# A change to a kernel

A Trainium2 kernel in raw Bass. Each change is traced through the code before it is run; then its result is given, and at the end why.

## The inputs

From the reference program:

~~~python
D_MODEL = 1024
BATCH = 1
SEQ = 128
DEPTH = 1
DEC_BATCH = 1
DEC_SEQ = 256
PAST_LEN = 128
GRID_W = 64
EPS = 1e-6
N_MOD = 6
A_HEADS = 8
A_HEAD_DIM = 64
A_V_DIM = 2 * A_HEAD_DIM
A_QK_W = A_HEADS * 2 * A_HEAD_DIM
A_V_W = A_HEADS * A_V_DIM
Q_BLOCK = 128
ROPE_BASE = 10000.0
S_INNER = 2 * D_MODEL
S_HEADDIM = 64
S_HEADS = S_INNER // S_HEADDIM
S_GROUPS = 4
S_HPG = S_HEADS // S_GROUPS
S_STATE = 128
S_CONV = 3
S_CHUNK = 128
S_CONV_CH = S_INNER + 2 * S_GROUPS * S_STATE
N_EXPERTS = 16
EC_FACTOR = 2
D_FF = 2 * D_MODEL
IN_SIZES = (A_QK_W, A_QK_W, A_V_W, S_INNER, S_CONV_CH, 2 * S_HEADS, 2 * D_MODEL)
IN_SPLIT = tuple(sum(IN_SIZES[:i + 1]) for i in range(len(IN_SIZES) - 1))
IN_WIDTH = sum(IN_SIZES)
kernel_name = 'hybrid_diffattn_ssd_ec_diffusion_step'
~~~

The reference program's inputs, by name, type and shape:

~~~text
x_prompt: float32 [1, 128, 1024]
x_sample: float32 [1, 256, 1024]
cache_k: float32 [1, 1, 128, 8, 128]
cache_v: float32 [1, 1, 128, 8, 128]
state_ssd: float32 [1, 1, 2, 32, 64, 128]
c: float32 [1, 1024]
c_ctx: float32 [1024]
w_ada: float32 [1, 1024, 6144]
b_ada: float32 [1, 6144]
g_pre_mix: float32 [1, 1024]
g_post_mix: float32 [1, 1024]
g_pre_ffn: float32 [1, 1024]
g_post_ffn: float32 [1, 1024]
w_in: float32 [1, 1024, 10304]
lam_q1: float32 [1, 64]
lam_k1: float32 [1, 64]
lam_q2: float32 [1, 64]
lam_k2: float32 [1, 64]
w_subln: float32 [1, 128]
conv_w: float32 [1, 3, 3072]
conv_b: float32 [1, 3072]
dt_bias: float32 [1, 2, 32]
a_log: float32 [1, 2, 32]
d_skip: float32 [1, 32]
w_ssd_norm: float32 [1, 2048]
w_o_attn: float32 [1, 1024, 1024]
w_o_ssd: float32 [1, 2048, 1024]
w_out: float32 [1, 1024, 1024]
w_router: float32 [1, 1024, 16]
w_gate: float32 [1, 16, 1024, 2048]
w_up: float32 [1, 16, 1024, 2048]
w_down: float32 [1, 16, 2048, 1024]
~~~

## The kernel

This version passes the check below. Parts that the changes do not touch are left out, as marked.

~~~python
import math
from contextlib import ExitStack
import numpy as np
import concourse.bass as bass
from concourse import mybir
F32 = mybir.dt.float32
U32 = mybir.dt.uint32
ALU = mybir.AluOpType
ACT = mybir.ActivationFunctionType
AX = mybir.AxisListType
P = 128
NT = 3
NTOK = NT * P
D = 1024
KT = D // P
EPS = 1e-6
CW = 512
A_HEADS, A_HD, A_VD = 8, 64, 128
S_INNER, S_HEADS, S_HD, S_GROUPS, S_STATE = 2048, 32, 64, 4, 128
S_HPG = S_HEADS // S_GROUPS
NE, CAP_P, CAP_S, D_FF = 16, 16, 32, 2048
CAP = CAP_P + CAP_S
HALF = P // 2
GE = 4
# ... lines 25 to 30 left out
FF_SLOTS = 6
C_ID, C_ON, C_TF, C_TB, C_COS, C_SIN, C_IO, C_END = 0, 128, 256, 384, 512, 768, 1024, 1026
HEAD_ORDER = np.arange(P).reshape(2, 2, 2, A_HD // 4).transpose(0, 2, 1, 3).reshape(P)
ADA_ORDER = (0, 2, 1, 3, 4, 5, 6, 7, 8, 9, 10, 11)
V_A, V_B, V_DT, V_AL, V_DS, V_END = 0, 96, 209, 273, 337, 369
def mixer_chunks():
    todo = [(("ada", n), "w_ada", ADA_ORDER[n] * CW, 0, slot) for n, slot in enumerate((0, 1, "a", "b"))]
    ring = [(("x", 4), "w_in", B0, 0), (("x", 5), "w_in", C0, 0)]
    for g in range(S_GROUPS):
# ... lines 40 to 55 stand in the diff
def by_partition(block):
    return block.reshape(KT, P, -1).transpose(1, 0, 2).reshape(P, -1)
def lay_out_small(inputs):
    def col(name):
        return np.asarray(inputs[name], np.float32).reshape(-1, P).T
    def row(name):
# ... lines 62 to 73 left out
def lay_out_weights(inputs):
# ... lines 75 to 80 left out
    gate, up, down = (np.asarray(inputs[n])[0] for n in ("w_gate", "w_up", "w_down"))
# ... lines 82 to 123 left out
        self.eng, self.sem, self.n = eng, sem, 0
# ... lines 125 to 129 left out
def build(nc, t_in, t_out, consts, scratch):
    ctx = ExitStack()
    with ctx:
        arena = ctx.enter_context(nc.sbuf_tensor("arena", [P, 53184], F32))
        psum = ctx.enter_context(nc.psum_tensor("psum", [P, 8, 512], F32))
        sems = {}
        def sem(name):
            if name not in sems:
                sems[name] = ctx.enter_context(nc.semaphore(name))
            return sems[name]
        def at(kib, *shape):
            n = int(np.prod(shape))
            off = int(kib * 256)
            assert off + n <= 53184, (kib, shape)
            v = arena[:, off:off + n]
            if len(shape) == 1:
                return v
            names = "abcd"[:len(shape)]
            return v.rearrange(f"p ({' '.join(names)}) -> p {' '.join(names)}",
                               **{k: s for k, s in zip(names[1:], shape[1:])})
        slots = [at(16 * s, KT, CW) for s in range(FF_SLOTS)]
        slot_pairs = [at(32 * s, 2, KT * CW) for s in range(FF_SLOTS // 2)]
        cst = at(96, C_END)
        ident, tri_f, tri_b = cst[:, C_ID:C_ID + P], cst[:, C_TF:C_TF + P], cst[:, C_TB:C_TB + P]
        ones = cst[:, C_ON:C_ON + P]
# ... lines 155 to 163 left out
        vec_a, vec_b = vecs[:, V_A:V_B], vecs[:, V_B:V_DT]
        dt_bias, a_neg, d_skip = vecs[:, V_DT:V_AL], vecs[:, V_AL:V_DS], vecs[:, V_DS:V_END]
        cond = at(109, KT, 32)
        mod = small(48, 2)
# ... lines 168 to 171 left out
        free_after_ssd = sm[0]
# ... lines 173 to 178 left out
        h1T = at(110, KT, NTOK)
        mergedT = at(122, KT, NTOK)
# ... lines 181 to 205 left out
        gsT = at(192.25, KT, NTOK)
# ... lines 207 to 210 left out
        gaT = at(190, KT, NTOK)
# ... lines 212 to 214 left out
        prob = at(71, 2, 2, NTOK)
        amix = at(77, 2, NTOK)
# ... lines 217 to 223 stand in the diff
        wr, wr_scaled = at(free_after_ssd, KT, NE), at(free_after_ssd + 0.5, 2, KT, NE)
        wr_shift, wr_bias = at(free_after_ssd + 1.5, 2, KT, NE), at(free_after_ssd + 2.5, 2, NE)
        l_bias = at(free_after_ssd + 2.625, 2, NE)
# ... lines 227 to 231 left out
        early_6, early_7a, early_7b = at(178, KT, CW), at(194, 6, CW), at(130, 2, CW)
# ... lines 233 to 242 left out
        sq_out = at(166, D)
        ysq_out = at(162, 2, CW)
# ... lines 245 to 251 stand in the diff
        diag = at(203.75, 2, 4, P)
# ... lines 253 to 259 stand in the diff
        chunk_no = {c[0]: n for n, c in enumerate(MIXER_CHUNKS)}
        chunk_slot = [c[4] for c in MIXER_CHUNKS]
        slot_load = [chunk_slot[:n].count(s_) for n, s_ in enumerate(chunk_slot)]
        last_in_slot = [max([m for m in range(n) if chunk_slot[m] == s_], default=None) for n, s_ in enumerate(chunk_slot)]
        AT = {}
        units = [(g, t) for g in range(S_GROUPS) for t in range(NT)]
        def beside(g, t):
            if g + 1 < S_GROUPS:
                return [[("x", g + 1, 0), ("x", g + 1, 1)], [("x", g + 1, 2), ("x", g + 1, 3), ("z", g + 1, 0)],
                        [("z", g + 1, 1), ("z", g + 1, 2)]][t]
# ... lines 270 to 283 stand in the diff
        beside_experts = {(n // 6, n % 6): p for n, p in enumerate(pieces, 4)}
        n_dispatch = len(beside_experts)
# ... lines 286 to 291 left out
        def place(n):
            if n == 15:
                return "ff_early6", 2, early_6
            s_, count = ((n - 9) % FF_SLOTS, 2) if n < 15 else ((n - 16) % FF_SLOTS, 3)
# ... lines 296 to 306 left out
        def _(pe):
            n_p, n_x, n_f, n_t = [0], [0], [0], [0]
            x_ring = [4, 4, 0]
            AT["chunk_end"] = {}
            def p_written():
                pe.wait_ge(sem("p_free"), n_p[0])
            def x_written():
                pe.wait_ge(sem("x_free"), n_x[0])
            def p_bank(k=1):
                n = n_p[0]
                n_p[0] += k
                if n + k > 4:
                    pe.wait_ge(sem("p_free"), n + k - 4)
                return psum[:, n % 4] if k == 1 else None
            def p_done(mm):
                mm.then_inc(sem("p_ready"), 1)
            def x_bank():
                n = n_x[0]
                n_x[0] += 1
                first, size, since = x_ring
                if n - since >= size:
                    pe.wait_ge(sem("x_free"), n - size + 1)
                return psum[:, first + (n - since) % size]
            def x_ring_is(first, size):
                x_written()
                x_ring[:] = first, size, n_x[0]
            def x_done(mm):
                mm.then_inc(sem("x_ready"), 1)
            def chunk(*key):
                n = chunk_no[key]
                slot = chunk_slot[n]
                pe.wait_ge(sem(f"w_in_slot{slot}"), 16 * (slot_load[n] + 1))
                return weight_slot[slot]
            def chunk_used(key, signal="p_ready", value=None):
                AT["chunk_end"][chunk_no[key]] = (signal, n_p[0] if value is None else value)
            def cm_tile(key, ct, src=None, by_block=False):
                src = h1T if src is None else src
# ... lines 344 to 364 left out
            def ada(n, b):
                w = chunk("ada", n)
                for k in range(KT):
                    q = k % 4
                    mm = pe.matmul(b[32 * q:32 * q + 32, :], cond[:, k, :], w[:, k, :], start=k < 4, stop=k >= 4,
                                   tile_position=(0, 32 * q))
                return mm
            def ada_cm(j):
# ... lines 373 to 382 stand in the diff
                ada_at.append(("p_free", n_p[0]))
            ada_at = []
            AT["ada_x"] = []
# ... lines 386 to 416 left out
            for ts in ((0,), (1, 2)):
                b = p_bank()
                for i, t in enumerate(ts):
                    for k in range(KT):
                        mm = pe.matmul(b[:, i * 64:(i + 1) * 64], h1T[:, k, t * P:(t + 1) * P], dt_w[:, k, :],
                                       start=k == 0, stop=k == KT - 1)
                p_done(mm)
# ... lines 424 to 429 stand in the diff
            for t in range(NT):
                transposes([BC[:, g, TOK[t]:TOK[t] + P] for g in range(4)])
            btm_at = n_x[0]
# ... lines 433 to 487 left out
                        pe.wait_ge(sem("x_free"), btm_at)
# ... lines 489 to 514 left out
                        pe.wait_ge(sem("x_free"), hT1_at)
# ... lines 516 to 524 left out
            pe.wait_ge(sem("x_free"), cm_at[5])
            for j in range(2):
                n0 = n_p[0]
                p_bank(4)
                for k2 in range(2):
# ... lines 530 to 532 left out
                    key = ("o_ssd", 2 * j + k2)
                    w = chunk(*key)
                    for ct in range(4):
# ... lines 536 to 539 left out
                        if k2 == 1:
                            p_done(mm)
                    if k2 == 1:
                        chunk_used(key)
# ... lines 544 to 578 stand in the diff
            assert n_p[0] % 2 == 0
            AT["attn"] = n_p[0]
            pe.wait_ge(sem("p_free"), AT["v"])
# ... lines 582 to 585 left out
            def scores(i):
                h, t = pairs[i]
                k0, kn = (0, P) if t == 0 else (P, NTOK)
# ... lines 589 to 608 left out
            for i in range(NA + 2):
                if i + 1 < NA:
                    if pairs[i + 1][1] == 0:
                        pe.wait_ge(sem("f_free"), ropes[2 * pairs[i + 1][0] + 1])
# ... lines 613 to 622 left out
                if i >= NA:
                    ct = i - NA
# ... lines 625 to 627 left out
                    pe.wait_ge(sem("x_free"), o_at[NA - 4])
                    out_of_attn(ct, range(KT - 1))
                if 1 <= i <= NA:
                    h, t = pairs[i - 1]
                    pe.wait_ge(sem("x_free"), aT_at[i - 1])
# ... lines 633 to 637 left out
                    x_done(mm)
                if 2 <= i <= NA + 1:
# ... lines 640 to 649 stand in the diff
                x_done(pe.matmul(b[:, :], ones, diag[:, n % 2].rearrange("p q r -> p (q r)"), start=True, stop=True))
            AT["oTa"] = n_x[0]
            AT["aT_last"] = aT_at[-1]
            x_ring_is(4, 4)
            for j in range(2):
                for ct in range(4 * j, 4 * j + 4):
                    if ct >= 2:
                        n = n_p[0]
                        p_bank()
# ... lines 659 to 679 left out
                        pe.wait_ge(sem("x_free"), x2_at[t, k // 4])
# ... lines 681 to 684 left out
            def mixer_out(t, j, between={}):
                w_o = chunk("out", j)
                n = 2 * TILES.index(t) + j
                if n >= 4:
                    pe.wait_ge(sem("yg_ready"), n - 3)
# ... lines 690 to 712 left out
            def sample_part(b, q, k):
                for t in (1, 2):
                    mm = pe.matmul(b[:, q * P:(q + 1) * P], x[:, t, k * P:(k + 1) * P], S0_s[:, t - 1, :],
                                   start=t == 1, stop=t == 2)
# ... lines 717 to 726 stand in the diff
            x_to_cm(0, 0)
# ... lines 728 to 734 stand in the diff
            for q in range(2):
                mm = sample_part(first_bank, q, q)
# ... lines 737 to 749 left out
            for half in range(2):
                b = p_bank() if half else x_bank()
                for q in range(4):
# ... lines 753 to 758 stand in the diff
            pe.wait_ge(sem("pads_zero"), 3)
            def piece(kind, n):
                number = piece_no[kind, n]
# ... lines 762 to 792 left out
            def combine(g, half):
# ... lines 794 to 799 left out
                for n, t in enumerate(TILES):
                    bank = combine_banks(g)[half][n]
# ... lines 802 to 807 left out
            def first_expert():
                x_in = xe0[:, :, 0, :]
# ... lines 810 to 815 left out
                for c in range(EC):
# ... lines 817 to 822 left out
                    elif c < 6:
                        pe.wait_ge(sem(f"ff_slot{c}"), 16)
                        w = slots[c]
                    else:
                        name, count, w = place(c)
# ... lines 828 to 834 stand in the diff
                        j, up = (c - 8) // 2, c % 2
                        bank, src, k0 = 5 + j, hT, KT * up
                    opens, closes = c < 8 or not up, c < 8 or up
# ... lines 838 to 851 left out
                    if c < 8:
                        mm.then_inc(sem("gu_ready" if up else "ff_used"), 1)
                        if up and j:
                            h_to_cm(j - 1)
                    else:
                        mm.then_inc(sem(f"d_ready{j}" if up else "ff_used"), 1)
                    if up:
                        piece_after(0, c // 2)
            def unit(m):
                if m >= FIRST_PAIR:
                    p, count = pair_place(m)
                    pe.wait_ge(sem(f"ff_pair{p}"), 16 * count)
                    return slots[2 * p], slots[2 * p + 1]
                for n in (2 * m, 2 * m + 1):
                    name, count, _ = place(n)
                    pe.wait_ge(sem(name), 16 * count)
# ... lines 868 to 975 left out
        def _(sp):
            sp.dma_start(vecs, t_in["vectors"]).then_inc(sem("vec_in"), 16)
            sp.dma_start(x_cm.rearrange("p k n -> p (k n)"), t_in["x_cm"]).then_inc(sem("x_in"), 16)
# ... lines 979 to 987 stand in the diff
                    sp.wait_ge(sem(name), value)
                sp.dma_start(weight_slot[slot].rearrange("p k n -> p (k n)"), mixer_w[n]).then_inc(sem(f"w_in_slot{slot}"), 16)
                if n == chunk_no["x", 4]:
                    sp.dma_start(lam_in.rearrange("p a d -> p (a d)"), t_in["lam"]).then_inc(sem("lam_in"), 16)
                if n == chunk_no["x", 5]:
                    sp.dma_start(dt_w.rearrange("p k n -> p (k n)"), dt_cols).then_inc(sem("dtw_in"), 16)
                    sp.dma_start(cst[:, C_TF:C_END], consts[:, C_TF:C_END]).then_inc(sem("const_rest"), 16)
# ... lines 995 to 997 left out
            def load_early(c, dst, k0, n=None):
                n_ = dst.shape[1]
                n = c if n is None else n
                sp.dma_start(dst.rearrange("p k n -> p (k n)"), expert_w[n // EC, n % EC // 2, :, n % 2, k0 * CW:(k0 + n_) * CW])\
                  .then_inc(sem(f"ff_early{c}"), 16)
            def chunk_used_up(c):
                if c >= 8 and c % 2:
                    sp.wait_ge(sem(f"d_ready{(c - 8) // 2}"), 1)
                elif c % 2:
                    sp.wait_ge(sem("gu_ready"), c // 2 + 1)
                else:
                    sp.wait_ge(sem("ff_used"), c // 2 + 1)
            def unit_used_up(m):
                e, u = divmod(m, 6)
                if e == NE - 1 and u == 2:
                    sp.wait_ge(sem("down_half"), e)
                elif u < 4:
                    sp.wait_ge(sem("up_ready" if u % 2 else "gate_ready"), 2 * e - 1 + u // 2)
                else:
                    sp.wait_ge(sem("down_ready" if u == 5 else "down_half"), e)
            used("o_attn", 0)
            load(0, 0)
            sp.wait_ge(sem("x_ready"), AT["aT_last"])
            load(4, 4)
# ... lines 1022 to 1037 stand in the diff
            load_early(8, early_8b, 4)
            for n in range(9, 15):
# ... lines 1040 to 1049 left out
            for m in range(FIRST_PAIR, 6 * NE):
                p, _ = pair_place(m)
                unit_used_up(m - 3)
                if m < 6 * NE - 3:
                    sp.dma_start(slot_pairs[p], expert_w[m // 6, m % 6]).then_inc(sem(f"ff_pair{p}"), 16)
# ... lines 1055 to 1058 left out
                else:
                    sp.dma_start(slots[2 * p].rearrange("p k n -> p (k n)"), expert_w[m // 6, m % 6, :, 0])\
                      .then_inc(sem(f"ff_pair{p}"), 16)
                    for h in range(2):
                        sp.dma_start(slots[2 * p + 1][:, 4 * h:4 * h + 4].rearrange("p k n -> p (k n)"),
                                     expert_w[m // 6, m % 6, :, 1, 4 * h * CW:4 * (h + 1) * CW])\
                          .then_inc(sem(f"ff_{'last' if m == 6 * NE - 1 else 'mid'}{h}"), 16)
            for n, t in enumerate(TILES[:2]):
                sp.wait_ge(sem("out_ready"), n + 1)
                sp.dma_start(t_out["xs"][0, (t - 1) * P:t * P, :], x[:, t, :]).then_inc(sem("x_stored"), 16)
            for h in range(2):
                sp.wait_ge(sem("out_ready"), NT + h)
                sp.dma_start(t_out["xp"][0][:, h * CW:(h + 1) * CW], x[:, 0, h * CW:(h + 1) * CW]).then_inc(sem("x_stored"), 16)
            sp.wait_ge(sem("x_stored"), 16 * (NT + 1))
# ... lines 1073 to 1086 left out
            pool.wait_ge(sem("x_free"), AT["csT"])
# ... lines 1088 to 1108 left out
                    pool.wait_ge(sem("x_ready"), AT["y"][u - 2])
# ... lines 1110 to 1144 left out
            pool.wait_ge(sem("x_ready"), AT["routed"])
# ... lines 1146 to 1152 left out
        def _(act):
            n_p, n_t, n_c = [0], [0], [0]
            use_of_conv = []
            def p_take():
                n = n_p[0]
                n_p[0] += 1
                act.wait_ge(sem("p_ready"), n + 1)
                return psum[:, n % 4]
            def p_free(ins):
                return ins.then_inc(sem("p_free"), 1)
# ... lines 1163 to 1169 left out
            act.wait_ge(sem("x_in"), 16)
            act.activation(x_sq.rearrange("p k n -> p (k n)"), x_cm.rearrange("p k n -> p (k n)"), ACT.Square)\
               .then_inc(sem("x_sq_ready"), 1)
            def ada(j):
                b = p_take()
                if j >= 2:
                    act.wait_ge(sem("x_ready"), AT["ada_x"][j - 2])
                p_free(act.activation(mod_rows[:, j % 2, :], b[:, :], ACT.Copy))
# ... lines 1178 to 1190 left out
                act.wait_ge(sem("p_free"), n_p[0])
# ... lines 1192 to 1203 left out
                act.wait_ge(sem("p_free"), n)
# ... lines 1205 to 1243 left out
            def distances(u):
                g, t = units[u]
                for d in range(2):
                    n = 2 * u + d
                    act.wait_ge(sem(f"cs_in{n % 4}"), 16 * (n // 4 + 1))
                    for h in range(S_HPG):
                        e_ = ebuf[:, n % 4, h, :]
                        last = act.activation(e_, e_, ACT.Identity, scale=-1.0,
                                              bias=cs[:, t, 32 * d + 8 * g + h:32 * d + 8 * g + h + 1])
                    last.then_inc(sem("d_ready"), 1)
            def decays(u):
# ... lines 1255 to 1257 left out
                act.activation(e_, e_, ACT.Exp, scale=-1.0).then_inc(sem("e_ready"), 1)
                act.wait_ge(sem("x_free"), AT["cb"][u])
                for h in range(S_HPG):
                    last = act.activation(ebuf[:, 2 * (u % 2) + 1, h, :], cbm[:, u % 2, 0, :], ACT.Copy,
                                          scale=dt[:, t, 8 * g + h:8 * g + h + 1])
                last.then_inc(sem("wf_ready"), 1)
# ... lines 1264 to 1276 left out
            for i in range(KT):
                b = p_take()
                if i >= 2:
# ... lines 1280 to 1286 stand in the diff
                act.wait_ge(sem("f_ready"), n_f[0])
                b = psum[:, 4]
                if kind in ("q", "k"):
                    i = n_rope[0]
                    n_rope[0] += 1
                    if i >= 2:
                        act.wait_ge(sem("rope_done"), i - 1)
                    act.activation((qT if kind == "q" else kT)[:, n, 0:P], b[:, 0:P], ACT.Copy)
                    act.activation(rope_raw[:, i % 2, :], b[:, P:NTOK], ACT.Copy).then_inc(sem("f_free"), 1)
                    act.wait_ge(sem("f_free"), n_f[0])
                    for p0 in range(0, P, 32):
                        p1 = p0 ^ 32
# ... lines 1299 to 1310 stand in the diff
                    b = p_take()
                    vb = 0 if t == 0 else t + 1
                    p_free(act.activation(vT[:, vb, j * CW:(j + 1) * CW], b[:, :], ACT.Copy))
# ... lines 1314 to 1325 left out
            for i in range(NA):
                if i + 1 < NA:
# ... lines 1328 to 1335 stand in the diff
                    act.wait_ge(sem("merged_ready"), KT + i - 1)
                p_free(act.activation(proj_tmp[:, i % 2, :], b[:, 0:NTOK], ACT.Copy, scale=0.5))
            def y_square(t, j):
                if t != TILES[0]:
                    act.wait_ge(sem("p_free"), n_p[0] - 1)
# ... lines 1341 to 1352 left out
            act.wait_ge(sem("x_free"), AT["oTa"])
# ... lines 1354 to 1359 left out
            l_exp(1)
# ... lines 1361 to 1368 stand in the diff
                n_ = GE * cap
                for q in range(4):
                    k = 4 * half + q
                    last = act.activation(xe0[:, k, :, o:o + cap], b[:, q * n_:(q + 1) * n_].rearrange("p (e c) -> p e c", c=cap),
# ... lines 1373 to 1379 left out
            def diagonals(n):
# ... lines 1381 to 1383 left out
                for q in range(4):
                    act.activation(diag[:, n % 2, q, :], ident, ACT.Copy,
                                   scale=gpost[:, KT + 4 * j + q, cnd:cnd + 1]).then_inc(sem("diag2_ready"), 1)
            def staged(e, bank, width, c0, qs=(0, 1)):
                i = e % GE
                for q in qs:
                    for dst, lo in ((stage_s, 0), (stage_p, CAP_S)):
                        cp = act.activation(dst[CAP_S * i:CAP_S * (i + 1), c0 + q * width:c0 + (q + 1) * width],
                                            psum[HALF * q + lo:HALF * q + lo + CAP_S, bank, 0:width], ACT.Copy)
                cp.then_inc(sem("stage_written"), 1)
# ... lines 1394 to 1400 stand in the diff
            act.wait_ge(sem("h_done"), 6)
            for e in range(1, NE):
# ... lines 1403 to 1405 left out
                for u in range(2):
# ... lines 1407 to 1409 left out
                    act.activation(sg_wide, psum[:, hidden_banks(e, u)[0], :], ACT.Silu).then_inc(sem("sg_wide_ready"), 1)
# ... lines 1411 to 1426 left out
        def _(dve):
            c = Count(dve, sem("dve_step"))
            n_x, n_t, n_c = [0], [0], [0]
            x_ring = [4, 4, 0]
            z_at = {}
            def x_take():
                n = n_x[0]
                n_x[0] += 1
                dve.wait_ge(sem("x_ready"), n + 1)
                first, size, since = x_ring
                return psum[:, first + (n - since) % size]
            def x_free(ins):
                return ins.then_inc(sem("x_free"), 1)
# ... lines 1440 to 1442 left out
            def x_settle():
                dve.wait_ge(sem("x_free"), n_x[0])
            def wide(v, n):
                return v.unsqueeze(2).broadcast_to([v.shape[0], v.shape[1], n])
# ... lines 1447 to 1465 left out
            for t in range(NT):
                dve.tensor_scalar(rdiag[:, t, :], ident, stat[:, t:t + 1], None, ALU.mult).then_inc(sem("rdiag_ready"), 1)
# ... lines 1468 to 1471 left out
            def ada_cm(s):
                j = ADA_ORDER[s]
                m4 = mod[:, 4 * j:4 * j + 4, :]
                b = x_take()
                parts = b[:, :].rearrange("p (a q r) -> p a r q", a=4, q=4)[:, :, 0:2, :]
# ... lines 1477 to 1482 stand in the diff
                return dve.tensor_copy(dst[:, KT + lo:KT + lo + n, :], mod[:, sh + lo:sh + lo + n, :])
            for half in range(2):
                ada_cm(2 * half)
# ... lines 1486 to 1499 left out
            dve.wait_ge(sem("x_ready"), n_x[0])
            for col in (0, P + 1, PAD + 1):
                last = dve.memset(raw2[:, :, col:col + 1], 0.0)
            last.then_inc(sem("pads_ready"), 1)
# ... lines 1504 to 1520 left out
            def items(todo):
                prev = None
                for it in [*todo, None]:
                    nxt = None
                    if it and it[0] == "x":
# ... lines 1526 to 1528 left out
                        nxt = (conv_out, i, BC[:, 4 * (it[1] - 4) + it[2], :] if it[1] >= 4 else xs[:, it[2], :])
                    elif it and it[0] == "z":
                        nxt = (z_out, it[1], it[2])
# ... lines 1532 to 1537 stand in the diff
            link(dve.tensor_tensor(dt, dt, bias3, ALU.add))
            link(dve.tensor_scalar(cs, dt, -1.0, None, ALU.mult))
# ... lines 1540 to 1551 left out
            link(dve.scalar_tensor_tensor(dt, dt, 0.0, e_cs, ALU.max, ALU.add))
            dve.wait_ge(sem("a_exp"), 1)
# ... lines 1554 to 1559 stand in the diff
            b = x_take()
            x_free(dve.tensor_copy(cs, b[:, 0:NT * 64].rearrange("p (t h) -> p t h", h=64)))
            b = x_take()
# ... lines 1563 to 1567 left out
            dve.wait_ge(sem("x_ready"), n_x[0])
# ... lines 1569 to 1679 left out
            dve.wait_ge(sem("stored"), 32 * S_GROUPS)
            dve.wait_ge(sem("p_free"), AT["gs"])
# ... lines 1682 to 1690 stand in the diff
                i = n_rope[0]
                n_rope[0] += 1
                dst = qT[:, h, P:NTOK] if kind == "q" else kT[:, h, 2 * P:4 * P]
# ... lines 1694 to 1708 left out
            def mix(j):
                n = keys(j)
                dve.wait_ge(sem("p_free"), AT["scores"][j] + 2)
# ... lines 1712 to 1719 left out
            for i in range(NA + 2):
# ... lines 1721 to 1728 left out
                if 1 <= i <= NA:
# ... lines 1730 to 1735 left out
                    dve.tensor_tensor_reduce(out=o_junk, in0=o_sb[:, j % 4, :], in1=o_sb[:, j % 4, :],
                                             scale=1.0 / A_VD, scalar=EPS, op0=ALU.mult, op1=ALU.add,
                                             accum_out=stat[:, 16 + j % 4:17 + j % 4]).then_inc(sem("oms_ready"), 1)
                if 2 <= i <= NA + 1:
# ... lines 1740 to 1747 stand in the diff
                    pw[0] += 1
                    dve.tensor_scalar(o_sb[:, j % 4, :], o_sb[:, j % 4, :], stat[:, 12 + j % 4:13 + j % 4], None, ALU.mult)\
# ... lines 1750 to 1765 left out
                                      None, ALU.mult).then_inc(sem("diag_ready"), 1)
            def merge(i):
                dve.wait_ge(sem("p_free"), AT["attn_end"] + i + 1)
                tv = proj_tmp[:, i % 2, :]
                link(dve.scalar_tensor_tensor(tv, gaT[:, i, :], 1.0, tv, ALU.add, ALU.mult))
                dve.tensor_tensor(mergedT[:, i, :], mergedT[:, i, :], tv, ALU.add).then_inc(sem("merged_ready"), 1)
# ... lines 1772 to 1791 left out
                dve.wait_ge(sem("p_free"), at_)
                cols_ = slice(j * CW, (j + 1) * CW)
                dve.tensor_tensor(y[:, t, cols_], psum[:, (at_ - 1) % 4], Gb[:, min(t, 1), cols_], ALU.mult)\
                   .then_inc(sem("yg_ready"), 1)
            def y_mean(t):
                m = TILES.index(t)
                dve.wait_ge(sem("p_free"), AT["w_out"][2 * m + 1])
# ... lines 1799 to 1803 left out
                dve.wait_ge(sem("yg_ready"), 2 * m + 2)
# ... lines 1805 to 1832 left out
            def columns(dst, experts, o, cap):
                iv = idx_f[0:NE, o:o + cap].unsqueeze(1).broadcast_to([NE, experts, cap])
                dve.tensor_tensor(dst[0:NE, :].rearrange("p (e c) -> p e c", c=cap), iv,
                                  wide(ident[0:NE, 0:experts], cap), ALU.mult).then_inc(sem("idx_ready"), 1)
# ... lines 1837 to 1871 left out
            x_turned(0, 0)
# ... lines 1873 to 1879 stand in the diff
            x_settle()
# ... lines 1881 to 1890 left out
            for k in range(4):
                last = dve.tensor_scalar(xe0[:, k, :, CAP_S:CAP], b[:, k * HALF:(k + 1) * HALF].rearrange("p (e c) -> p e c", c=CAP_P),
# ... lines 1893 to 1903 left out
            def piece(kind, n):
# ... lines 1905 to 1920 left out
                elif kind == "turn" and n < 2:
                    last = dve.tensor_copy(Gt_s[:, 2 * n:2 * n + 2, :].rearrange("p j t -> p (j t)"), b[:, :])
                elif kind == "turn":
                    last = dve.tensor_copy(Gt_p.rearrange("p j t -> p (j t)"), b[:, :])
                elif kind == "xe_s":
                    last = dve.tensor_scalar(xeT[:, n, :, 0:CAP_S], b[:, 0:(NE - GE) * CAP_S].rearrange("p (e c) -> p e c", c=CAP_S),
                                             aff2[:, n, 1:2], aff2[:, KT + n, 1:2], ALU.mult, ALU.add)
                elif kind == "xe_p":
                    m_ = (NE - GE) * CAP_P
                    for q in range(2):
                        k = 2 * n + q
                        last = dve.tensor_scalar(xeT[:, k, :, CAP_S:CAP], b[:, q * m_:(q + 1) * m_].rearrange("p (e c) -> p e c", c=CAP_P),
                                                 aff2[:, k, 0:1], aff2[:, KT + k, 0:1], ALU.mult, ALU.add)
                else:
                    last = dve.tensor_copy(Gb[:, n // 2, (n % 2) * CW:(n % 2 + 1) * CW], b[:, :])
                last.then_inc(sem("piece_free"), 1)
# ... lines 1937 to 1939 left out
            def combined(g, half):
                for n, t in enumerate(TILES):
                    dve.wait_ge(sem("comb_ready"), 6 * g + 3 * half + n + 1)
                    acc = y[:, t, half * CW:(half + 1) * CW]
                    bank = psum[:, combine_banks(g)[half][n], :]
                    if g == 0:
                        dve.tensor_copy(acc, bank).then_inc(sem("comb_done"), 1)
                    else:
                        dve.tensor_tensor(acc, acc, bank, ALU.add).then_inc(sem("comb_done"), 1)
            def first_hidden_to_cm(j):
                dve.wait_ge(sem("hT_psum"), j + 1)
                dve.tensor_copy(hT[:, 4 * j:4 * j + 4, :].rearrange("p (q a) s -> p a q s", a=2),
# ... lines 1952 to 1958 stand in the diff
                piece_after(0, j)
# ... lines 1960 to 2049 left out
~~~

## The check

Each version is built for the chip and then run in the instruction-level simulator with its race detector on. The run must end, and the outputs must be finite and agree with the reference within bounds. A version can fail by a data race, a semaphore race, a deadlock, NaN or inf, wrong values, a read of memory that it has not written, or a refusal by the build. The simulator fills memory that was never written with NaN and refuses most reads of bytes that still belong to an earlier tile.

## Change 1, to the kernel above

~~~diff
--- before.py
+++ after.py
@@ -40,16 +40,16 @@
         ring += [(("x", g), "w_in", X0 + g * CW, 0), (("z", g), "w_in", Z0 + g * CW, 0)]
     ring += [(("g", j), "w_in", GS0 + j * CW, 0) for j in range(2)]
     ring += [(("o_ssd", 2 * j + k), "w_o_ssd", j * CW, k) for j in range(2) for k in range(2)]
-    todo += [(*c, n % 2) for n, c in enumerate(ring)]
+    ring = [(*c, n % 2) for n, c in enumerate(ring)]
     def w_in(kind, j, slot):
         return (kind, j), "w_in", {"q": Q0, "k": K0, "v": V0, "ga": GA0}[kind] + j * CW, 0, slot
-    def ada(n, slot=3):
+    def ada(n, slot):
         return ("ada", n), "w_ada", ADA_ORDER[n] * CW, 0, slot
-    todo += [w_in("v", 0, 2), w_in("v", 1, 3), w_in("q", 0, 0), w_in("k", 0, 1), w_in("ga", 0, 2), ada(4), ada(5)]
-    todo += [w_in("q", 1, 0), ada(6), w_in("k", 1, 1), ada(7), w_in("ga", 1, 2), ada(8), ada(9)]
-    todo += [(("o_attn", 0), "w_o_attn", 0, 0, 0), ada(10)]
+    todo += [*ring[:2], ada(4, "d"), ada(5, "e"), *ring[2:-1]]
+    todo += [ada(6, 2), ada(7, 3), ada(8, "b"), ada(9, "f"), ada(10, "a"), ada(11, "g"), ring[-1]]
+    todo += [w_in("v", 0, 2), w_in("v", 1, 3), w_in("q", 0, 0), w_in("k", 0, 1), w_in("ga", 0, 2)]
+    todo += [w_in("q", 1, 0), w_in("k", 1, 1), w_in("ga", 1, 2), (("o_attn", 0), "w_o_attn", 0, 0, 0)]
     todo += [(("out", 0), "w_out", 0, 0, 2), (("o_attn", 1), "w_o_attn", CW, 0, 3), (("out", 1), "w_out", CW, 0, 1)]
-    todo += [ada(11, "c")]
     return todo
 MIXER_CHUNKS = mixer_chunks()
 EC = 12
@@ -217,7 +217,7 @@
         aT = at(80, 2, NTOK)
         o_sb = at(83, 4, P)
         o_junk = at(85, P)
-        proj_tmp = at(86, 2, NTOK)
+        proj_tmp, ssd_proj = at(86, 2, NTOK), at(free_after_ssd, 2, NTOK)
         x = at(110, NT, D)
         hT = at(122, 16, HALF)
         xe = at(126, KT, HALF)
@@ -245,7 +245,6 @@
         h_sb = at(156, 2, 2 * P)
         sg = at(158, 2, 2 * P)
         h_wide, sg_wide = at(156, CW), at(158, CW)
-        late_row = at(160, CW)
         Gb = at(170, 2, D)
         xeT = at(178, KT, NE - GE, CAP)
         Gt_p, Gt_s = at(196, 4, P), at(198, 4, 2 * P)
@@ -253,7 +252,8 @@
         yg = at(178, NT, D)
         mod_rows = at(89.25, 2, CW)
         weight_slot = {0: slots[0], 1: slots[1], 2: slots[2], 3: slots[3], "a": slots[4], "b": at(134, KT, CW),
-                       "c": early_6}
+                       "d": at(156, KT, CW), "e": at(73, KT, CW), "f": at(176.25, KT, CW), "g": slots[5]}
+        ada_part = at(205.5, CW)
         last_sq = at(32, 2, NT, CW)
         mixer_w, expert_w, dt_cols = t_in["mixer_chunks"], t_in["expert_chunks"], t_in["dt_columns"]
         NM = len(MIXER_CHUNKS)
@@ -270,14 +270,14 @@
             return [[("g", i) for i in range(3)], [("g", i) for i in range(3, 6)], [("g", 6), ("g", 7)]][t]
         pairs = [(h, t) for h in range(A_HEADS) for t in range(NT)]
         NA = len(pairs)
-        middle, ending = {}, {}
+        middle = {}
         for h in range(A_HEADS - 1):
             middle[3 * h], middle[3 * h + 1], middle[3 * h + 2] = ("q", h + 1), ("k", h + 1), ("ga", h)
-            if 1 <= h <= 5:
-                ending[3 * h] = ("ada", 3 + h)
-        middle[NA - 3], middle[NA - 2], middle[NA - 1] = ("ada", 9), ("ga", 7), ("ada", 10)
-        def modulations(i):
-            return [work[i][1] for work in (middle, ending) if i in work and work[i][0] == "ada"]
+        middle[NA - 2] = ("ga", 7)
+        def ada_sums(n):
+            return weight_slot[chunk_slot[chunk_no["ada", n]]][:, 0:2, :]
+        def ada_rows(n):
+            return weight_slot[chunk_slot[chunk_no["ada", n]]][:, 2, :]
         TILES = (1, 2, 0)
         pieces = [("index", "s"), ("index", "p"), ("turn", 0), ("turn", 1), ("turn", 2)]
         pieces += [("xe_s", k) for k in range(KT)] + [("xe_p", n) for n in range(KT // 2)]
@@ -373,10 +373,26 @@
                 pe.wait_ge(sem(ada_at[j][0]), ada_at[j][1])
                 b = x_bank()
                 for ct in range(4):
-                    row = late_row if j == 11 else mod_rows[:, j % 2]
-                    mm = pe.transpose(b[:, ct * P:(ct + 1) * P], row[:, ct * P:(ct + 1) * P], ident)
+                    mm = pe.transpose(b[:, ct * P:(ct + 1) * P], mod_rows[:, j % 2, ct * P:(ct + 1) * P], ident)
                 x_done(mm)
                 AT["ada_x"].append(n_x[0])
+            def ada_summed(n):
+                pe.wait_ge(sem("ada_step"), 16 * (n - 2))
+                b = x_bank()
+                for q in range(4):
+                    mm = pe.matmul(b[32 * q:32 * q + 32, :], ones[:, 0:32], ada_sums(n + q // 2)[:, q % 2, :],
+                                   start=True, stop=True, tile_position=(0, 32 * q))
+                x_done(mm)
+                summed_at[n] = n_x[0]
+            def ada_turned(n):
+                pe.wait_ge(sem("x_free"), summed_at[n])
+                b = x_bank()
+                for ct in range(4):
+                    mm = pe.transpose(b[:, ct * P:(ct + 1) * P], ada_rows(n)[:, ct * P:(ct + 1) * P], ident)
+                x_done(mm)
+                for m in (n, n + 1):
+                    chunk_used(("ada", m), "x_ready", n_x[0])
+            summed_at = {}
             def first_ada(n):
                 p_done(ada(n, p_bank()))
                 chunk_used(("ada", n))
@@ -424,6 +440,9 @@
             AT["dt"] = n_p[0]
             for ct in range(4):
                 cm_tile(("x", 0), ct)
+                if ct == 1:
+                    ada_summed(4)
+            ada_turned(4)
             x_items = {0: n_t[0] + 4}
             n_t[0] += 7
             pe.wait_ge(sem("t_used"), after_bc)
@@ -544,35 +563,39 @@
                     else:
                         mm.then_inc(sem("half_used"), 1)
                         chunk_used(key, "half_used", j + 1)
+                    if j and k2 == 0:
+                        ada_summed(6)
+            ada_turned(6)
+            ada_summed(8)
             fills = []
             def fill(kind, n):
                 if n_f[0]:
                     pe.wait_ge(sem("f_free"), n_f[0])
                 n_f[0] += 1
                 b = psum[:, 4]
-                if kind == "ada":
-                    ada(n, b).then_inc(sem("f_ready"), 1)
-                    chunk_used((kind, n), "f_ready", n_f[0])
-                    ada_at.append(("f_free", n_f[0]))
-                else:
-                    key = (kind, n // 4)
-                    w = chunk(*key)
-                    for k in range(KT):
-                        mm = pe.matmul(b[:, 0:NTOK], w[:, k, n % 4 * P:(n % 4 + 1) * P], h1T[:, k, :],
-                                       start=k == 0, stop=k == KT - 1)
-                    mm.then_inc(sem("f_ready"), 1)
-                    if n % 4 == 3:
-                        chunk_used(key, "f_ready", n_f[0])
+                key = (kind, n // 4)
+                w = chunk(*key)
+                for k in range(KT):
+                    mm = pe.matmul(b[:, 0:NTOK], w[:, k, n % 4 * P:(n % 4 + 1) * P], h1T[:, k, :],
+                                   start=k == 0, stop=k == KT - 1)
+                mm.then_inc(sem("f_ready"), 1)
+                if n % 4 == 3:
+                    chunk_used(key, "f_ready", n_f[0])
                 if kind in ("q", "k"):
                     ropes.append(n_f[0])
                     AT["qk_last"] = n_f[0]
             ropes = []
-            x_ring_is(5, 3)
             AT["v0"] = n_p[0]
             for t in range(NT):
                 tm_tile(("v", 0), t)
+                if t == 0:
+                    ada_turned(8)
+            ada_summed(10)
             for t in range(NT):
                 tm_tile(("v", 1), t)
+                if t == 0:
+                    ada_turned(10)
+                    x_ring_is(5, 3)
                 if t < 2:
                     fill(("q", "k")[t], 0)
             AT["v"] = n_p[0]
@@ -640,10 +663,6 @@
                     pe.wait_ge(sem("on_ready"), i - 1)
                     transposes([o_sb[:, (i - 2) % 4, :]])
                     o_at.append(n_x[0])
-                for n in modulations(i - 1):
-                    ada_cm(n)
-                if i in ending:
-                    fill(*ending[i])
             def spread(n):
                 pe.wait_ge(sem("diag_ready"), 4 * (n + 1))
                 b = x_bank()
@@ -717,10 +736,6 @@
                 return mm
             mixer_out(0, 0, {2: turn_sample, 6: lambda: router(2)})
             mixer_out(0, 1, {2: sample_affinity})
-            pe.wait_ge(sem("yg_ready"), 3)
-            p_done(ada(11, p_bank()))
-            chunk_used(("ada", 11))
-            ada_at.append(("p_free", n_p[0]))
             pe.wait_ge(sem("idx_ready"), 1)
             b = x_bank()
             x_done(pe.matmul(b[:, 0:GE * CAP_S], ones[0:NE, :], idx0_s[0:NE, :], start=True, stop=True))
@@ -728,7 +743,6 @@
             x_to_cm(0, 1)
             router(0)
             AT["routed"] = n_x[0]
-            ada_cm(11)
             pe.wait_ge(sem("yg_ready"), 6)
             pe.wait_ge(sem("S0_ready"), 2)
             first_bank = p_bank()
@@ -753,6 +767,7 @@
                     k = 4 * half + q
                     mm = pe.matmul(b[:, q * HALF:(q + 1) * HALF], x[:, 0, k * P:(k + 1) * P], S0_p, start=True, stop=True)
                 (p_done if half else x_done)(mm)
+            assert (n_p[0] - 1) % 4 == 0
             pe.wait_ge(sem("p_free"), n_p[0] - 1)
             first_half_at = n_x[0]
             pe.wait_ge(sem("x_free"), first_half_at)
@@ -828,7 +843,7 @@
                         pe.wait_ge(sem(name), 16 * count)
                     if c < 8:
                         j, up = c // 2, c % 2
-                        bank, src, k0 = 2 * up + j % 2, x_in, 0
+                        bank, src, k0 = 2 * up + 1 - j % 2, x_in, 0
                         if not up:
                             pe.wait_ge(sem("h_done"), j + 1)
                     else:
@@ -979,9 +994,11 @@
             def used(*key):
                 name, value = AT["chunk_end"][chunk_no[key]]
                 sp.wait_ge(sem(name), value)
-            for n in range(NM - 1):
+            for n in range(NM):
                 slot, m = chunk_slot[n], last_in_slot[n]
-                if slot in (2, 3) and m is None:
+                if n == chunk_no["ada", 5]:
+                    used("ada", 2)
+                if n == chunk_no["ada", 6]:
                     sp.wait_ge(sem("ssd_over"), 1)
                 if m is not None:
                     name, value = AT["chunk_end"][m]
@@ -1022,16 +1039,14 @@
             used("o_attn", 1)
             load(3, 3)
             sp.wait_ge(sem("attn_over"), 1)
-            sp.dma_start(early_6.rearrange("p k n -> p (k n)"), mixer_w[NM - 1]).then_inc(sem("w_in_slotc"), 16)
             load(5, 5)
+            load_early(6, early_6, 0)
             load_early(7, early_7a, 0)
             used("out", 0)
             load(2, 2)
             used("out", 1)
             load(1, 1)
             load_early(7, early_7b, 6)
-            used("ada", 11)
-            load_early(6, early_6, 0)
             sp.wait_ge(sem("yg_ready"), 6)
             load_early(8, early_8a, 0)
             sp.wait_ge(sem("x_free"), AT["routed"])
@@ -1280,7 +1295,7 @@
                     act.wait_ge(sem("merged_ready"), i - 1)
                 else:
                     act.wait_ge(sem("ssd_over"), 1)
-                p_free(act.activation(proj_tmp[:, i % 2, :], b[:, 0:NTOK], ACT.Copy, scale=0.5))
+                p_free(act.activation(ssd_proj[:, i % 2, :], b[:, 0:NTOK], ACT.Copy, scale=0.5))
             n_f, n_rope = [0], [0]
             def filled(kind, n):
                 n_f[0] += 1
@@ -1299,12 +1314,7 @@
                         last = act.activation(rope_partner[p0:p0 + 32, i % 2, :], rope_raw[p1:p1 + 32, i % 2, :], ACT.Copy)
                     last.then_inc(sem("partner_ready"), 1)
                     return
-                elif kind == "ga":
-                    last = act.activation(gaT[:, n, :], b[:, 0:NTOK], ACT.Tanh, scale=0.5)
-                else:
-                    act.wait_ge(sem("x_ready"), AT["ada_x"][n - 2])
-                    last = act.activation(mod_rows[:, n % 2, :], b[:, :], ACT.Copy)
-                last.then_inc(sem("f_free"), 1)
+                act.activation(gaT[:, n, :], b[:, 0:NTOK], ACT.Tanh, scale=0.5).then_inc(sem("f_free"), 1)
             act.wait_ge(sem("merged_ready"), KT)
             for j in range(2):
                 for t in range(NT):
@@ -1328,8 +1338,6 @@
                     exps(i + 1)
                 if i in middle:
                     filled(*middle[i])
-                if i in ending:
-                    filled(*ending[i])
             for i in range(KT):
                 b = p_take()
                 if i >= 2:
@@ -1361,8 +1369,6 @@
             l_exp(2)
             y_square(0, 0)
             y_square(0, 1)
-            b = p_take()
-            p_free(act.activation(late_row, b[:, :], ACT.Copy))
             x_square(0)
             def to_experts(half, cnd, o, cap):
                 b = p_take()
@@ -1394,7 +1400,7 @@
             for j in range(4):
                 act.wait_ge(sem("gu_ready"), j + 1)
                 act.wait_ge(sem("h_done"), j + 1)
-                act.activation(sg[:, j % 2, :], psum[:, j % 2, 0:2 * P], ACT.Silu).then_inc(sem("sg_ready"), 1)
+                act.activation(sg[:, j % 2, :], psum[:, 1 - j % 2, 0:2 * P], ACT.Silu).then_inc(sem("sg_ready"), 1)
             for j in range(2):
                 act.wait_ge(sem(f"d_ready{j}"), 1)
                 staged(0, 5 + j, 2 * P, j * CW)
@@ -1477,6 +1483,37 @@
                 x_free(dve.tensor_reduce(m4, parts, AX.X, ALU.add))
                 x_settle()
                 link(dve.tensor_tensor(m4, m4, wide(vec_a[:, 4 * j:4 * j + 4], 2), ALU.add))
+            ada_ops = [(n, k, c_) for n in range(4, 12) for k in range(KT) for c_ in (1, 0)]
+            ada_done = [0]
+            def ada_steps(count):
+                for i in range(ada_done[0], ada_done[0] + count):
+                    n, k, c_ = ada_ops[i]
+                    slot = chunk_slot[chunk_no["ada", n]]
+                    w, by = weight_slot[slot], cond[:, k, c_:c_ + 1]
+                    if (k, c_) == (0, 1):
+                        dve.wait_ge(sem(f"w_in_slot{slot}"), 16 * (slot_load[chunk_no["ada", n]] + 1))
+                    if k == 0:
+                        if i:
+                            dve.wait_ge(sem("ada_step"), i)
+                        dve.tensor_scalar(w[:, 0, :] if c_ == 0 else ada_part, w[:, 0, :], by, None, ALU.mult)\
+                           .then_inc(sem("ada_step"), 1)
+                    else:
+                        so_far = w[:, 0, :] if c_ == 0 else ada_part
+                        dve.wait_ge(sem("ada_step"), i - 1)
+                        dve.scalar_tensor_tensor(w[:, 1, :] if (k, c_) == (KT - 1, 1) else so_far, w[:, k, :], by, so_far,
+                                                 ALU.mult, ALU.add).then_inc(sem("ada_step"), 1)
+                ada_done[0] += count
+            def ada_row(n):
+                b = x_take()
+                x_free(dve.tensor_copy(ada_rows(n), b[:, :]))
+            def ada_out(n):
+                b = x_take()
+                parts = b[:, :].rearrange("p (a q r) -> p a q r", a=4, q=4)
+                for m in (n, n + 1):
+                    j, q = ADA_ORDER[m], 2 * (m - n)
+                    last = dve.tensor_tensor(mod[:, 4 * j:4 * j + 4, :], parts[:, :, q:q + 2, 0],
+                                             wide(vec_a[:, 4 * j:4 * j + 4], 2), ALU.add)
+                x_free(last)
             def affine(dst, sc, sh, gain, lo=0, n=KT):
                 dve.scalar_tensor_tensor(dst[:, lo:lo + n, :], mod[:, sc + lo:sc + lo + n, :], 1.0,
                                          wide(vec_a[:, gain + lo:gain + lo + n], 2), ALU.add, ALU.mult)
@@ -1532,6 +1569,10 @@
                     if prev:
                         prev[0](*prev[1:])
                     prev = nxt
+                    if it and it[0] == "x" and it[1] >= 4:
+                        ada_steps(4)
+                    if it == ("x", 0, 2):
+                        ada_row(4)
             items([("x", 4 + j, c_) for j in range(2) for c_ in range(4)])
             dve.wait_ge(sem("p_free"), AT["dt"])
             bias3 = dt_bias.unsqueeze(1).broadcast_to([P, NT, 64])
@@ -1554,6 +1595,7 @@
             link(dve.tensor_scalar(a_neg, a_neg, -1.0, None, ALU.mult))
             dve.tensor_tensor(tmp_a, dt, a_neg.unsqueeze(1).broadcast_to([P, NT, 64]), ALU.mult).then_inc(sem("da_ready"), 1)
             items([("x", 0, c_) for c_ in range(4)])
+            ada_out(4)
             for t in range(NT):
                 b = x_take()
                 x_free(dve.tensor_copy(BTM[:, t, :], b[:, :]))
@@ -1682,9 +1724,22 @@
             x_settle()
             dve.memset(lam_t[:, 6:7], 0.0).then_inc(sem("ssd_over"), 1)
             for i in range(KT):
+                if i == 4:
+                    ada_steps(18)
+                    ada_row(6)
+                    ada_steps(4)
                 dve.wait_ge(sem("p_free"), AT["gs"] + i + 1)
-                dve.scalar_tensor_tensor(mergedT[:, i, :], gsT[:, i, :], 1.0, proj_tmp[:, i % 2, :],
+                dve.scalar_tensor_tensor(mergedT[:, i, :], gsT[:, i, :], 1.0, ssd_proj[:, i % 2, :],
                                          ALU.add, ALU.mult).then_inc(sem("merged_ready"), 1)
+                ada_steps((7, 7, 7, 11, 7, 7, 6, 0)[i])
+            ada_out(6)
+            ada_steps(6)
+            ada_row(8)
+            ada_steps(6)
+            ada_out(8)
+            ada_steps(10)
+            ada_row(10)
+            ada_out(10)
             x_ring[:] = 5, 3, n_x[0]
             n_rope = [0]
             def rope(kind, h):
@@ -1740,8 +1795,6 @@
                     h, t = divmod(i - 2, NT)
                     b = x_take()
                     x_free(dve.tensor_scalar(oTa[:, h, t * P:(t + 1) * P], b[:, 0:P], vec_b[:, 112:113], None, ALU.mult))
-                for n in modulations(i - 1):
-                    ada_cm(n)
                 if 1 <= i <= NA:
                     j = i - 1
                     dve.wait_ge(sem("pow_done"), pw[0] + 1)
@@ -1873,7 +1926,6 @@
             x_turned(0, 1)
             x_mean(0)
             logits(0)
-            ada_cm(11)
             affinity(0)
             b = x_take()
             x_free(dve.tensor_copy(affT[0:NE, 0:P], b[0:NE, 0:P]))
@@ -1952,7 +2004,7 @@
                                 psum[:, 4, 0:2 * P].rearrange("p (a q s) -> p a q s", a=2, q=2)).then_inc(sem("hT_done"), 1)
             for j in range(4):
                 dve.wait_ge(sem("sg_ready"), j + 1)
-                dve.tensor_tensor(h_sb[:, j % 2, :], sg[:, j % 2, :], psum[:, 2 + j % 2, 0:2 * P], ALU.mult)\
+                dve.tensor_tensor(h_sb[:, j % 2, :], sg[:, j % 2, :], psum[:, 3 - j % 2, 0:2 * P], ALU.mult)\
                    .then_inc(sem("h_done"), 1)
                 if j:
                     first_hidden_to_cm(j - 1)
~~~

### Trace

1. Hunks in order.
- `mixer_chunks`: ada(4..11) leave the attention part of the list. ada 4, 5 go to new slots "d", "e" after `ring[:2]`; ada 6..11 go to 2, 3, "b", "f", "a", "g" before `ring[-1]`.
- `ssd_proj = at(free_after_ssd, 2, NTOK)` is new; `late_row` and slot "c" go; "d" at 156, "e" at 73, "f" at 176.25 and "g" = `slots[5]` come; `ada_part` is at 205.5.
- `ending` and `modulations` go; `ada_sums` and `ada_rows` come.
- PE: `ada_summed`, `ada_turned`; calls around x0, o_ssd and v; `x_ring_is(5, 3)` moves; ada 11 block removed; assert; gate/up bank parity flipped.
- SP: the loop runs to NM, new waits, `early_6` load moved.
- ACT: `ssd_proj`, `ada` fills removed, late_row copy removed, sg bank flipped.
- DVE: `ada_steps`, `ada_row`, `ada_out`, calls, bank flip.

2. Chunk order. The list is ada0..3, x4, x5, ada4 "d", ada5 "e", `ring[2:-1]`, ada6..11, `ring[-1]`, v0, v1, q0, k0, ga0, q1, k1, ga1, o_attn0, out0, o_attn1, out1. The ring has 2+8+2+4 = 16 entries, so `ring[-1]` is ("o_ssd", 3) in slot 1. Ring parity was fixed before the split, so slots stay alternating. ada(n) for n≥4 reads `ADA_ORDER[n]`, defined to 11. Sound.

3. Count of DVE steps. `ada_ops` has 8 chunks × 16 = 128. Calls: `items` for x4, x5 gives 8 items × 4 = 32, so ada 4 and 5 finish there. x0 items do not step (`it[1] >= 4`). In the merge loop: i=0..3 give 7+7+7+11 = 32, total 64. At i=4, 18 more gives 82, then `ada_row(6)`, 4 gives 86, then 7 gives 93, i=5 7 gives 100, i=6 6 gives 106, i=7 0. Then 6 gives 112, `ada_row(8)`, 6 gives 118, 10 gives 128. Every step is run.

4. PE waits: `ada_summed(n)` waits `ada_step` ≥ 16(n−2). n=4: 32. n=6: 64. n=8: 96. n=10: 128. Each pair n, n+1 ends at 16(n+2−4) = 16(n−2). Agrees. Does the last increment imply all earlier ones? Increments come from one strict-FIFO engine, and the step count reaching the total means all fired.

5. Step dependencies. Op i at k≥1 waits `ada_step` ≥ i−1, that is, ops 0..i−2 complete. Its accumulator was written by op i−2 (same c_), index i−2, so count i−1 covers it. At k=0 it waits ≥ i, all earlier. For c_=1 it writes `ada_part` from w[:,0]; c_=0 then writes w[:,0] in place, after the c_=1 op finished reading (wait ≥ i). For k=0, c_=1 of the next chunk, `ada_part` was last read by the (7,1) op two before; covered. At (7,1) output is w[:,1,:] from `ada_part`; w[:,1] was read as weight by k=1 ops long finished. So sums: row 0 is c=0, row 1 is c=1. Matches `ada_sums` `[:, 0:2, :]`.

6. Is `cond[:, k, c_]` the condition column? `cond` is at(109, KT, 32), 1 KiB; the PE `ada` uses 32 columns as stationary and `ada_cm` takes row offsets r in 0:2. So columns 0 and 1 of each 32-block are the two conditions, with the sum of four q quarters giving the sum over K. The scalar is [P,1] fp32, legal. Is `cond` alive in the merge loop? `cond` occupies 109 to 110, and h1T starts at 110. What fills it is elided. The old code used it through ada 11, after attention. It was alive there.

7. `ada_summed` writes bank partitions 32q to 32q+32: ones[:,0:32] stationary, moving `ada_sums(n+q//2)[:, q%2, :]`, 512 columns, one bank, fp32. So q=0: chunk n, c 0; q=1: chunk n c 1; q=2, 3: chunk n+1. Each is start=True in its own quadrant; the zero region is bank × written quadrants, so they do not clear each other. The Trainium skill's PSUM page states that quadrant rule. All are column tiles of row tile 0 over full K, which may share a bank. `ada_row` copies the bank to `ada_rows(n)` = w[:,2,:] of chunk n, [128, 512]; w[:,2] was last read at k=2, done. `ada_turned(n)` transposes four [128,128] pieces: output column p in a block comes from partition p, 32q copies. `parts` is p a q r with 128 = q4 × r32; `parts[:, :, q:q+2, 0]` with q=0 for m=n and 2 for m=n+1 gives [P,4,2], conditions 0, 1. Shape matches `mod[:, 4j:4j+4, :]` and `wide(...)`. One PSUM tensor input. Good.

8. Is `ada_out`'s x_free attached only to the last op enough? DVE is FIFO; two writes in order, but completion of the first before the last: the same strict FIFO stream, one engine. The reads of `mod` later: `affine` reads mod after which wait? Formerly `x_settle()` and `link`. Printed `ada_out` ends with x_free(last) and no settle. The readers of mod 4.. lie in elided lines; many `x_settle` calls or `x_ring` waits exist before them, and a `x_free` wait by count orders them. After `ada_out(10)`, attention runs with many x_take/x_free items, and `link` waits. Old mod use before the end of attention: `affine` for the mixer is ada 0–3. Uses of gains for ada 4+ (g_post and the like) come after attention.

9. Ordering of the w load against DVE's first step: waits `w_in_slot{slot}` 16×(slot_load+1). Slot 2: ada 6 is the first there, slot_load 0; v0 later 1, `chunk` uses the same formula. "a" carried ada 2 and "b" ada 3; ada 10 → second in "a", ada 8 → second in "b". Slot "g" is `slots[5]`, one load. Reload waits `last_in_slot`: v0 (slot 2) waits chunk_end of ada 6, set to ("x_ready", n_x) at `ada_turned(6)`. At that time PE finished transposing from row 2 of chunk 6, after all sums. Chunk 7's sums were read by `ada_summed`, earlier on PE, so also done. v1 likewise.

10. Deadlock check: v0's load waits `ada_turned(6)`; SP earlier issued ada 8..11, `ring[-1]`. "a" was used by ada 2 in an early phase; the SP loop is in list order, ada 6 waits `ssd_over` ≥ 1, and `ring[-1]` (o_ssd,3) now loads behind ada 6..11, all of which wait `ssd_over`. `ssd_over` is raised by DVE before the merge loop, after `stored`, `AT["gs"]` p_free. Does DVE need (o_ssd,3) before `ssd_over`? The merge loop at i waits p_free AT["gs"]+i+1, after. PE for g chunks precedes; o_ssd 0, 1, 2 load earlier. PE j=0 uses o_ssd 0, 1; ACT waits `ssd_over` for i<2. No cycle. What does o_ssd 3 reload behind? Slot 1, last ("o_ssd", 1) with signal p_ready at the end of j=0: PE j=0 finishes 4 banks; `p_bank(4)` needs p_free of earlier ones. Fine.

11. PE order around o_ssd: j=1, k2=0 (o_ssd 2) then `ada_summed(6)` waiting ada_step 64, then k2=1, p_done per ct for i=4..7. DVE: steps 64 are reached after i=3's 11 steps. i=0..3 need p_free gs+1..4: j=0 banks, freed by ACT with `merged_ready` waits. Does PE's `p_bank(4)` at j=1 wait for all j=0 frees? n+k−4 = n0, yes; ACT copies i=2,3 wait merged_ready ≥ i−1; DVE supplies. Then DVE i=4: 18 steps → ada_row(6), which needs `ada_summed(6)` x_ready: PE did it after k2=0 of j=1, at 64. No circular wait: ada_row precedes waiting p_free i=4. PE `x_bank` waits x_free of older items, all freed. `ada_turned(6)` waits x_free summed_at[6]; then `ada_out(6)` is after the loop. `ada_summed(8)` waits 96 steps: reached at i=5 (100). `x_bank` ring 4 banks of size 4: banks 4–7; two outstanding (turned 6, summed 8). DVE takes out(6), then 6 steps, row(8): order turned 6, summed 8 matches. Then steps to 118, `ada_out(8)`.

12. PE next: v0 tile t=0, then `ada_turned(8)`, t=1, 2. v tiles use p banks freed by ACT, which waits `merged_ready` ≥ 8. DVE merges all 8 in the loop before `ada_out(6)`. Then v0's load needs x_ready at `ada_turned(6)`. v0 is issued behind nothing else blocking: ring[-1] earlier. v1 also chunk_end of ada 7 from the same call. q0 (slot 0) waits o_ssd 2's end, "half_used". Good. `ada_summed(10)` waits 128: DVE reaches it after ada_out(8) which needs `ada_turned(8)`, issued after v0 tile 0. Good. Then v1 tile 0, `ada_turned(10)`, `x_ring_is(5,3)`, which waits for all x_free, including `ada_out(10)`. DVE: row(10), out(10), then ring = 5, 3. Consistent. The fill at t=0 uses `psum[:, 4]`, after the settle. Good; the fill comes after x_ring_is in program order.

13. x0 interplay. PE: `cm_tile(x0, ct)` for ct 0..3, `ada_summed(4)` after ct==1, so the x sequence depends on which bank type cm_tile uses (elided; `n_t`, "t_used" suggest x_bank or p_bank). `items` places `ada_row(4)` when it == ("x",0,2), after prev[0] (the output of item 1) was run and nxt for item 2 was taken. If cm_tile outputs in x banks with the take inside lines 1526–1528, order would be ct0, ct1, summed, ct2; DVE takes items at lines left out. If the take of item 2 were x_take it would mismatch, since `ada_row` follows item 2's head. But `AT["dt"] = n_p[0]` and DVE `wait p_free AT["dt"]`, ACT conversions by `n_t`/`n_c` indicate p banks read by ACT; the deciding lines are left out. `ada_summed(4)` between ct 1 and ct 2 and DVE's position between item 2's start and item 3's point to cm_tile running p banks with x entries absent. `ada_out(4)` follows items, ahead of the BTM takes, which the PE issues after `ada_turned(4)`. Agrees. Does `ada_turned(4)` wait for x_free at DVE's row(4), which follows item 2's work, needing PE ct 2 already issued? PE issues ct 2 and 3 first. With p ring depth 4 freed by ACT, no cycle shows.

14. Deadlock at the first ada_steps: the items for x4/x5 call ada_steps(4) waiting ada 4's "d" load. SP: ada 5 does `used("ada", 2)`, issued right after ada 4. ada 4 has no wait. ada 2's PE use: first_ada happens before x4. Fine. Why ada 2? "e" at 73..89, and `slots[4]` at 64..80 is ada 2's "a": overlap 73..80, ordered by that wait. `mod_rows` starts at 89.25 and "e" ends at 89. "d" spans 156..172, "b" 134..150, "f" 176.25..192.25.

15. Memory conflicts by lifetime. "f" meets `gsT` at 192.25 (end 204.25): touches, no overlap. `gaT` 190..202 is overlapped by "f" at 190..192.25 and by gsT; gaT is written in attention, `filled("ga")`. ga 0 comes at middle[2], after ACT's v copies, so after PE's v1 tiles, after `ada_turned(10)` issue; chunk 9 ("f") was last read by PE in `ada_summed(8)`, rows only in chunk 8. ACT's v1 p_take covers it. gaT writes are safe. "d" 156..172 before SSD: what lies there in SSD is left out; ada 4's last read is `ada_turned(4)` on PE, and "e" similarly its sums. Whether an elided tensor (cs broadcasts, ebuf) is written there earlier cannot be seen. "a" at 64..80 and "g" 80..96 for ada 10, 11, loaded after `ssd_over`: `prob` 71..77, `amix` 77..80, `aT` 80..83, `o_sb` 83, `proj_tmp` 86..89, `mod_rows` 89.25..93.25. `ssd_proj` moved off 86 because "g" covers it. Attention's `prob` is written by ACT after v; ordered by PE sums. `ada_rows(10)` lies in slot "a" row 2, 68..70, read by `ada_turned(10)`; exps of pair 0 write prob after scores, later on PE. Rope buffers elided, fed by fills after `x_ring_is`.

16. `ssd_proj` at `free_after_ssd`, 3 KiB; `wr` family starts there with loads elided. `wr_scaled` and `wr_shift` are computed from mod later; if `wr` itself is loaded from `pool` after attention it is ordered. wr occupies 0.5 KiB at its start; its load is left out. sm[0] is a running small offset below; `ada_part` at 205.5..207.5, arena ends 53184/256 = 207.75 KiB. `gsT` ends 204.25, `diag` 203.75..207.75 is used after attention. `ada_part` last step precedes attention. What else sits at 204.25..207.75 is left out.

17. Late phase. Removing one p use (ada 11) shifts p parity by one: `assert (n_p[0] - 1) % 4 == 0` records the position, and the gate/up bank flips 2·up + 1 − j%2: gate banks 1, 0, up 3, 2. ACT reads `1 − j%2`, DVE `3 − j%2`. Consistent. The removed `sp.wait used("ada", 11)` guarded early_6; load_early(6) now follows `attn_over`, 178..194. `yg` is at 178..190 and early_6 at 178..194!

18. `yg = at(178, NT, D)`: 12 KiB, 178..190. Formerly early_6's slot held ada 11 ("c", also at 178) after `attn_over`, so that region was already written by DMA then, and early_6 after ada 11's use. So the name yg must serve at another time: printed y-gating writes `y[:, t, cols_]`, and "yg_ready" is raised there. In the old code slot "c" was read by PE after `yg_ready` 3, so yg cannot have been written there between. That closes early_6. ga's end: `attn_over` is raised by an elided line but it guarded the ada 11 load at the same bytes, including gaT 190..194, as before.

19. `yg_ready` ≥ 3 wait removed on PE before ada 11: `mixer_out` waits n−3 for n ≥ 4, so p bank reuse by later `p_bank`s is guarded by p_free, and by `yg_ready` only for banks whose second reader is DVE. After the removal, who takes the bank? mixer_out n=0..5 use six banks; n=4 waits yg ≥ 1, n=5 waits yg ≥ 2. The next p_bank formerly was ada 11 (index +6, reuses n=2's bank, waits yg ≥ 3). Now the next is `first_bank`, after `yg_ready` ≥ 6. Router(0), x_to_cm and idx use x banks. Stronger wait; closed.

20. `ada_x` waits: ACT `ada(j)` j≥2 uses AT["ada_x"][j−2], still filled by `ada_cm` 0..3. `ada_at` only for first_ada. `ADA_ORDER` 4..11 identity, so mod rows fill fully. `vec_a` adding: first 48 entries, same as before.

21. Weighing. Counts, rings and shapes agree wherever printed; the riskiest accesses are "d" and "e" loaded over bytes of undisplayed early buffers, and `ada_out` without a settle. For the latter, later `wait_ge(sem("x_free"), …)` closes; for "e", `used("ada", 2)` is the line that closes it. The forecast is a pass, with residual risk of a data race in hidden neighbours.

Verdict before the run: it passes the check (chance of passing: 66 in 100).

### Result

The version failed with a data race.

~~~text
PsumBankConflict: PSUM bank conflict (core 0): PE WRITE(psum) and the earlier Activation READ(psum) both use PSUM bank 4, partitions 0-31, and nothing orders them: the earlier instruction is Activation instruction #626 and engine PE is only synchronized with Activation instructions through #625.
Prior Instruction I-5905 : ACT Activation wait:S[f_ready]>=24 out=[dt.float32@arena_set+51328:[[53184, 128], [1, 384]]] in=[dt.float32@psum_set+2048:[[4096, 128], [1, 384]], 0, 0.5, 0] func=ActivationFunctionType.Tanh  update:S[f_free]++1
Current Instruction I-1912 :  PE Matmult wait:S[diag_ready]>=4 out=[dt.float32@psum_set+2048:[[4096, 128], [1, 512]]] in=[dt.float32@arena_set+52160:[[53184, 128], [1, 512]], dt.float32@arena_set+24704:[[53184, 128], [1, 128]]] start_tensor_calc=True stop_tensor_calc=True tile_size=(128, 128) tile_position=(0, 0)  update:S[x_ready]++1
~~~

## Trying a fix

The PE write is `spread`'s matmul: wait `diag_ready` >= 4, `diag` at offset 52160, bank 4. The earlier Activation instruction #626 is the Tanh into `gaT[:, 7, :]` (190 KiB plus 7 x 1.5 KiB, offset 51328) that reads bank 4 for fill 24, sixteen q/k plus eight ga. `x_ring_is(4, 4)` waits for `x_free` only. A fill waits for the previous fill's `f_free`, so PE last waited for 23. Before the change the last fill was ada 10, and `ada_cm(10)` waited through `ada_at` for its `f_free`. Removing those attention fills left ("ga", 7) last with no such wait. The repair needs PE to wait for all `n_f[0]` frees before bank 4 joins the x ring; the ring switch covers every later use. The opposite switch, `x_ring_is(5, 3)`, already drains `x_free` before the first fill.

~~~diff
--- before.py
+++ after.py
@@ -670,4 +670,5 @@
             AT["oTa"] = n_x[0]
             AT["aT_last"] = aT_at[-1]
+            pe.wait_ge(sem("f_free"), n_f[0])
             x_ring_is(4, 4)
             for j in range(2):
~~~

The wait is for 24, exactly the number of increments ACT makes, and orders the last Tanh before any x write to bank 4. All fills are issued earlier on PE, and the Tanh needs nothing that PE issues after the switch, so no cycle appears. No memory or bank number changes. The remaining risk is a second fault in the late phase, where the x and p sequences each lost an item and some lines are left out. Chance of passing: 79 in 100.

The patched version passed the check.

The run confirms that the wait closes the reported bank conflict and that no second fault shows in the check; the patched version was not run on a chip. The patch cures the fault: all 24 fills are now freed before the x ring takes bank 4. It undoes no part of the change. It gives up only an overlap of PE's later work with the last Tanh. That every fill is issued before the ring switch rests partly on left-out lines of PE's attention loop, where the call that issues the `middle` fills stands; the message's `f_ready` >= 24 agrees with ga 7 as the last fill.

## Why change 1 failed

The deciding rule is in the Trainium skill's PSUM page: two engines' accesses to one bank and quadrant must be ordered. On a chip an overlap raises `PSUM_COLLISION` and can corrupt the read. No run here shows whether the two would overlap in time on a chip.

In the passing kernel the last of 31 fills was `("ada", 10)`, and the wait in `ada_cm(10)` for its `f_free` covered the Tanh of ga 7 as well.

The trace in hindsight. Step 20 is where the fault slipped by. It said, truly for the new code, "`ada_at` only for first_ada" and stopped there, without asking what the removed `ada_at.append(("f_free", n_f[0]))` had ordered. Step 19 did list one removed wait, `yg_ready` ≥ 3, but no step listed the `f_free` waits that left with `modulations(i - 1)`. Step 12 examined `x_ring_is(5, 3)` going in, and no step visited `x_ring_is(4, 4)` coming out.

The loop's printed `f_free` wait takes its value from `ropes[2 * pairs[i + 1][0] + 1]`, so it reaches at most the k fill of the last head, number 22, with ga 6 and ga 7 after it. The next `fill` covers ga 6; no printed wait covers ga 7.

Step 13 inferred the bank kind of `cm_tile` from indirect signs; that was unproven, though no failure came of it. Step 21 is false where it names "d", "e" and `ada_out` as the riskiest accesses and forecasts a pass. Its agreement of counts, rings and shapes did not include who had read bank 4 last: `x_ring_is(4, 4)` takes that bank over from the last fill with no wait on `f_free`. The step counts to 128 in step 3 recount correctly.

To carry over. When a change removes the last user of a bank with its own semaphore, list the waits that went with it, and check that the last remaining reader is waited for before another ring takes that bank over.
